# A change to a kernel

A Trainium2 kernel in raw Bass. Each change is traced through the code before it is run; then its result is given, and at the end why.

## The inputs

From the reference program:

~~~python
D_MODEL = 1024
BATCH = 1
SEQ = 1024
DEPTH = 2
DEC_BATCH = 1
DEC_SEQ = 32
PAST_LEN = 256
CHUNK = 64
N_MIXERS = 2
N_HEADS = 16
HEAD_DIM = D_MODEL // N_HEADS
PAST_CHUNKS = 8
REACH = PAST_CHUNKS * CHUNK
BAND = (PAST_CHUNKS + 1) * CHUNK
MAX_REL = 128
N_REL = 2 * MAX_REL + 1
MLP_BLOCK = 128
GMLP_WIDTH = D_MODEL
N_GROUPS = 16
GROUP_DIM = GMLP_WIDTH // N_GROUPS
D_FF = 2816
CONV_W = 3
N_A = (DEPTH + 1) // 2
N_B = DEPTH // 2
EPS = 1e-6
NEG = -1e30
kernel_name = "hybrid_chunk_band_attn_gmlp_convffn_step"
_drawn_inputs = setup_inputs
def setup_inputs(seed: int = 0) -> dict:
    key = jax.random.key(seed)
    ks = jax.random.split(key, 24)
    nrm = lambda k, shp, s: jax.random.normal(k, shp, jnp.float32) * s
    ca = min(REACH, PAST_LEN)
    return {
        "x_prompt": nrm(ks[0], (BATCH, SEQ, D_MODEL), 1.0),
        "x_sample": nrm(ks[1], (DEC_BATCH, DEC_SEQ, D_MODEL), 1.0),
        "cache_a_k": nrm(ks[2], (N_A, DEC_BATCH, ca, N_HEADS, HEAD_DIM), 1.0),
        "cache_a_v": nrm(ks[3], (N_A, DEC_BATCH, ca, N_HEADS, HEAD_DIM), 1.0),
        "state_ffn_conv": nrm(ks[4], (DEPTH, DEC_BATCH, CONV_W - 1, 2 * D_FF), 1.0),
        "ln_mix": 1.0 + nrm(ks[5], (DEPTH, D_MODEL), 0.05),
        "ln_ffn": 1.0 + nrm(ks[6], (DEPTH, D_MODEL), 0.05),
        "ln_final": 1.0 + nrm(ks[7], (D_MODEL,), 0.05),
        "a_w_qkv": nrm(ks[8], (N_A, D_MODEL, 3 * D_MODEL), D_MODEL ** -0.5),
        "a_rel_bias": nrm(ks[9], (N_A, N_HEADS, N_REL), 0.5),
        "a_w_o": nrm(ks[10], (N_A, D_MODEL, D_MODEL), D_MODEL ** -0.5),
        "b_w_in": nrm(ks[11], (N_B, D_MODEL, 2 * GMLP_WIDTH), D_MODEL ** -0.5),
        "b_v_norm": 1.0 + nrm(ks[12], (N_B, GMLP_WIDTH), 0.05),
        "b_w_s": nrm(ks[13], (N_B, N_GROUPS, MLP_BLOCK, MLP_BLOCK), MLP_BLOCK ** -0.5),
        "b_bias_s": 1.0 + nrm(ks[14], (N_B, N_GROUPS, MLP_BLOCK), 0.1),
        "b_w_out": nrm(ks[15], (N_B, GMLP_WIDTH, D_MODEL), GMLP_WIDTH ** -0.5),
        "f_w_up": nrm(ks[16], (DEPTH, D_MODEL, 2 * D_FF), D_MODEL ** -0.5),
        "f_conv_w": nrm(ks[17], (DEPTH, CONV_W, 2 * D_FF), CONV_W ** -0.5),
        "f_conv_b": nrm(ks[18], (DEPTH, 2 * D_FF), 0.02),
        "f_w_down": nrm(ks[19], (DEPTH, D_FF, D_MODEL), D_FF ** -0.5),
    }
def setup_inputs(seed=0):
    import zlib
    import numpy as np
    out = dict(_drawn_inputs(seed))
    spreads = {}
    factors = {'f_conv_b': 2.792}
    for name, (base, spread) in spreads.items():
        noise = np.random.default_rng([zlib.crc32(name.encode()), seed]).standard_normal(out[name].shape)
        drawn = base * np.exp(spread * noise) if base else spread * noise
        out[name] = __import__('jax').numpy.asarray(drawn.astype(out[name].dtype))
    for name, factor in factors.items():
        out[name] = (out[name] * factor).astype(out[name].dtype)
    return out
~~~

## The kernel

This version passes the check below. Parts that the changes do not touch are left out, as marked.

~~~python
from contextlib import ExitStack
import concourse.bass as bass
from concourse import mybir
F32 = mybir.dt.float32
F32R = mybir.dt.float32r
ALU = mybir.AluOpType
ACT = mybir.ActivationFunctionType
AX = mybir.AxisListType
P = 128
BANK = 512
EPS = 1e-6
NEG = -1e30
def build(nc, x_prompt, x_sample, cache_a_k, cache_a_v, state_ffn_conv, ln_mix, ln_ffn, ln_final,
          a_w_qkv, a_rel_bias, a_w_o, b_w_in, b_v_norm, b_w_s, b_bias_s, b_w_out,
          f_w_up, f_conv_w, f_conv_b, f_w_down,
          y_prompt, y_sample, new_k_prompt, new_v_prompt, new_k_sample, new_v_sample,
          new_gmlp_v, new_conv_prompt, new_conv_sample):
    SEQ, D = x_prompt.shape[1:]
    DEC = x_sample.shape[1]
    DEPTH = ln_mix.shape[0]
    HEADS, HD = cache_a_k.shape[3:]
    PAST = cache_a_k.shape[2]
# ... lines 23 to 25 left out
    GROUPS, MB = b_w_s.shape[1:3]
    FF = f_w_down.shape[1]
    KT = D // P
    GAP = 2
    TW = SEQ + DEC
    SMP = SEQ
    AW = TW + 2 * GAP
    CH = [(0, 352), (352, 352), (704, TW - 704)]
    NCH = len(CH)
    CONV_N = [352, 352, TW + GAP - 704]
    NB = SEQ // P
    BLOCKS = [(P * b, P) for b in range(NB)] + [(SMP, DEC)]
    CK = 64
    VAR = 3 * CK
    REV = 2 * P + CK
    PAIRS = HEADS * HD // P
    FT = FF // P
    FIT = FT // 2
    CT = 2 * FT
# ... lines 45 to 48 left out
    def sem(name):
        return ctx.enter_context(nc.semaphore(name))
    def hold(name, shape, dt=F32):
        return ctx.enter_context(nc.sbuf_tensor(name, shape, dt))
    x = hold("x", [P, KT, TW])
    gx_hi = hold("gx_hi", [P, KT, TW], F32R)
    gx_lo = hold("gx_lo", [P, KT, TW], F32R)
    rstd = hold("rstd", [P, TW])
    ident = hold("ident", [P, P])
    ones = hold("ones", [P, P])
    gains = hold("gains", [P, 5 * KT])
    taps = [hold(f"taps{i}", [P, 6, CT]) for i in range(DEPTH)]
# ... lines 61 to 63 left out
    psum = ctx.enter_context(nc.psum_tensor("psum", [P, 8, BANK], F32))
    squares = hold("squares", [P, 2, 352])
    total = hold("total", [P, TW])
    rs_col = hold("rs_col", [P, NB + 1])
    def region(*allocs):
        with ExitStack() as local:
            return [local.enter_context(nc.sbuf_tensor(*a)) for a in allocs]
    xin, par_rows = region(("xin", [P, NB + 1, D], F32), ("par_rows", [P, 7, P], F32))
    (q1, kT1, v0, v1, pA0, pB0, pA1, pB1, pT, o_hi, o_lo, q0, kT0, kc, vc, kcT, stage, bias, rel_tab, rel_rev,
     kout, neg_max, row_sum, row_inv) = region(
        ("q1", [P, SEQ + P], F32), ("kT1", [P, TW], F32), ("v0", [P, NB + 1, P], F32), ("v1", [P, NB + 1, P], F32),
        ("pA0", [P, 5 * P], F32), ("pB0", [P, 5 * P], F32), ("pA1", [P, 5 * P], F32), ("pB1", [P, 5 * P], F32),
        ("pT", [P, 3, 4 * P], F32), ("o_hi", [P, TW], F32R), ("o_lo", [P, TW], F32R),
        ("q0", [P, SEQ + P], F32), ("kT0", [P, TW], F32), ("kc", [P, 2, P], F32), ("vc", [P, 2, P], F32),
        ("kcT", [P, PAST], F32), ("stage", [P, TW], F32), ("bias", [P, 2, 2, 2 * P], F32),
# ... lines 79 to 82 left out
    (raw1, w_hi2, w_hi3, w_lo2, w_lo3, a_gate, a_val, s_gate, h_hiA, h_hiB, h_loA, h_loB,
     conv_t, prod, cur, tails, tails_row) = region(
        ("raw1", [P, 2048], F32), ("w_hi2", [P, 1024], F32R), ("w_hi3", [P, 1024], F32R),
        ("w_lo2", [P, 1024], F32R), ("w_lo3", [P, 1024], F32R),
        ("a_gate", [P, AW], F32), ("a_val", [P, AW], F32), ("s_gate", [P, TW + GAP], F32),
        ("h_hiA", [P, TW], F32R), ("h_hiB", [P, TW], F32R), ("h_loA", [P, TW], F32R), ("h_loB", [P, TW], F32R),
        ("conv_t", [P, 2, 354], F32), ("prod", [P, 2, 352], F32), ("cur", [P, 6, 2, 2], F32),
        ("tails", [P, 4, CT], F32), ("tails_row", [P, 2, P], F32))
# ... lines 91 to 101 stand in the diff
    def at_least(engine, semaphore, value):
        if not isinstance(value, int) or value > 0:
            engine.wait_ge(semaphore, value)
    passed = sem("passed")
    def stand(engine):
        engine.sem_inc(passed, 1)
    def chunk(t, c):
# ... lines 109 to 114 left out
    def linear(pe, out, hi, lo, c, norm=None, tiles=range(KT), stop=True):
        for k in tiles:
            if norm is not None:
                pe.wait_ge(Norm.lo, norm.tiles + KT * c + k + 1)
            cut = slice(k * P, (k + 1) * P)
            last = product(pe, out, (hi[:, cut], lo[:, cut]), (chunk(gx_hi[:, k, :], c), chunk(gx_lo[:, k, :], c)),
                           k == 0, k == tiles[-1] and stop)
        return last
    def psum_pair(first_bank, n):
        if n <= BANK:
            return psum[:, first_bank, :n]
        return psum[:, first_bank:first_bank + 2, :n // 2]
    class Norm:
# ... lines 128 to 143 left out
        def act_tile(self, act, c, d):
# ... lines 145 to 148 left out
            at_least(act, self.added, self.sums + k - 1)
# ... lines 150 to 153 left out
        def dve_tile(self, dve, c, d):
            if self.split:
                dve.wait_ge(self.hi, self.tiles + KT * c + d + 1)
                dve.scalar_tensor_tensor(chunk(gx_lo[:, d, :], c), chunk(x[:, d, :], c), self.gain(d),
                                         chunk(gx_hi[:, d, :], c), ALU.mult, ALU.subtract).then_inc(self.lo, 1)
# ... lines 159 to 168 left out
        COLS = ((slice(0, P), slice(0, NB)), (slice(0, DEC), slice(NB, NB + 1)))
        SPREAD = ((0, SEQ // 2, P, 6), (SEQ // 2, SEQ, P, 7), (SMP, TW, DEC, 6))
        def pe_columns(self, pe):
            pe.wait_ge(self.added, self.sums + KT * NCH)
            for b, (start, n) in enumerate(BLOCKS):
# ... lines 174 to 176 left out
        def dve_columns(self, dve):
            dve.wait_ge(self.c_sum, self.nth + 1)
            sums = psum[:, 7, :2 * (NB + 1)].rearrange("p (b i) -> p b i", i=2)
            for rows, cut in self.COLS:
                dve.tensor_scalar(rs_col[rows, cut], sums[rows, cut, 0], 1.0 / D, EPS, ALU.mult, ALU.add)\
                    .then_inc(self.c_mean, 1)
            for k, (rows, cut) in enumerate(self.COLS):
                dve.wait_ge(self.c_root, 2 * self.nth + k + 1)
                dve.reciprocal(rs_col[rows, cut], rs_col[rows, cut]).then_inc(self.c_inv, 1)
            dve.wait_ge(self.c_inv, 2 * self.nth + 2)
            for b, (start, n) in enumerate(BLOCKS):
                op = dve.tensor_scalar(total[:n, start:start + n], ident[:n, :n], rs_col[:n, b:b + 1], None, ALU.mult)
            op.then_inc(self.c_diag, 1)
        def act_roots(self, act):
            for k, (rows, cut) in enumerate(self.COLS):
                act.wait_ge(self.c_mean, 2 * self.nth + 2)
                act.activation(rs_col[rows, cut], rs_col[rows, cut], ACT.Sqrt).then_inc(self.c_root, 1)
        def pe_spread(self, pe, parts):
            for j in parts:
                a, b, n, bank = self.SPREAD[j]
# ... lines 197 to 199 left out
                pe.matmul(psum[:, bank, :b - a], ones[:n, :], total[:n, a:b], start=True, stop=True)\
                    .then_inc(self.c_spread, 1)
        def act_spread(self, act, parts):
            for j in parts:
                a, b, n, bank = self.SPREAD[j]
                act.wait_ge(self.c_spread, 3 * self.nth + j + 1)
                act.activation(rstd[:, a:b], psum[:, bank, :b - a], ACT.Copy).then_inc(self.c_ready, 1)
        def rstd_wait(self, engine, c):
            parts = max(j for j, (a, b, _, _) in enumerate(self.SPREAD) if a < CH[c][0] + CH[c][1])
            engine.wait_ge(self.c_ready, 3 * self.nth + parts + 1)
# ... lines 210 to 218 left out
    NB_COLS = [[(slice(0, P), slice(0, NB_HALF))],
               [(slice(0, P), slice(NB_HALF, NB)), (slice(0, DEC), slice(NB, NB + 1))]]
# ... lines 221 to 228 left out
    def nb_inverse(dve, g):
        dve.wait_ge(nb_sum, g + 1)
        sums = psum[:, 7, :2 * (NB + 1)].rearrange("p (b i) -> p b i", i=2)
        for rows, cut in NB_COLS[g]:
            dve.tensor_scalar(rs_col[rows, cut], sums[rows, cut, 0], 1.0 / D, EPS, ALU.mult, ALU.add)\
                .then_inc(nb_mean, 1)
        for k, (rows, cut) in enumerate(NB_COLS[g]):
            dve.wait_ge(nb_root, NB_AT[g] + k + 1)
            dve.reciprocal(rs_col[rows, cut], rs_col[rows, cut]).then_inc(nb_inv, 1)
        dve.wait_ge(nb_inv, NB_AT[g + 1])
        for b in NB_BLOCKS[g]:
            start, n = BLOCKS[b]
            op = dve.tensor_scalar(total[:n, start:start + n], ident[:n, :n], rs_col[:n, b:b + 1], None, ALU.mult)
        op.then_inc(nb_diag, 1)
    def nb_roots(act, g):
        for k, (rows, cut) in enumerate(NB_COLS[g]):
            act.wait_ge(nb_mean, NB_AT[g + 1])
            act.activation(rs_col[rows, cut], rs_col[rows, cut], ACT.Sqrt).then_inc(nb_root, 1)
    def nb_spreads(pe, parts):
        for j in parts:
            a, b, n, bank = Norm.SPREAD[j]
# ... lines 250 to 252 left out
            pe.matmul(psum[:, bank, :b - a], ones[:n, :], total[:n, a:b], start=True, stop=True).then_inc(nb_spread, 1)
    def nb_rstd(act, parts):
        for j in parts:
            a, b, n, bank = Norm.SPREAD[j]
            act.wait_ge(nb_spread, j + 1)
            act.activation(rstd[:, a:b], psum[:, bank, :b - a], ACT.Copy).then_inc(nb_ready, 1)
# ... lines 259 to 272 left out
    def x0_ready(engine, c, d):
        engine.wait_ge(x_act, min(LAST_BLOCK[c] + 1, ACT_HALVES))
        engine.wait_ge(x_dve, turned_by_dve(LAST_BLOCK[c]))
        if c == 0 and d == 0:
            engine.wait_ge(consts, 3)
            engine.wait_ge(par_done, 1)
# ... lines 279 to 286 left out
    FIRST_COLS = [[(slice(0, P), slice(0, 3))], [(slice(0, P), slice(3, 6))],
                  [(slice(0, P), slice(6, NB)), (slice(0, DEC), slice(NB, NB + 1))]]
    FIRST_AT = [0, 1, 2, 4]
    FIRST_CUT = [(0, 3 * P), (3 * P, 6 * P), (6 * P, TW)]
    def first_square(act, b):
        n = BLOCKS[b][1]
        act.wait_ge(x_in[b], 16)
        at_least(act, first_sq, b)
        junk = bias[:n, :, :, :].rearrange("p i h v -> p (i h v)")
        act.activation(junk, xin[:n, b, :], ACT.Square, accum_out=rs_col[:n, b:b + 1]).then_inc(first_sq, 1)
    def first_means(dve, g):
        dve.wait_ge(first_sq, min(3 * g + 3, NB + 1))
        for rows, cut in FIRST_COLS[g]:
            dve.tensor_scalar(rs_col[rows, cut], rs_col[rows, cut], 1.0 / D, EPS, ALU.mult, ALU.add)\
                .then_inc(first_mean, 1)
    def first_roots(act, g):
        for k, (rows, cut) in enumerate(FIRST_COLS[g]):
            act.wait_ge(first_mean, FIRST_AT[g] + k + 1)
            act.activation(rs_col[rows, cut], rs_col[rows, cut], ACT.Sqrt).then_inc(first_root, 1)
    def first_inverse(dve, g):
        for k, (rows, cut) in enumerate(FIRST_COLS[g]):
            dve.wait_ge(first_root, FIRST_AT[g] + k + 1)
            dve.reciprocal(rs_col[rows, cut], rs_col[rows, cut]).then_inc(first_inv, 1)
        dve.wait_ge(first_inv, FIRST_AT[g + 1])
        for b in range(3 * g, min(3 * g + 3, NB + 1)):
            start, n = BLOCKS[b]
            op = dve.tensor_scalar(total[:n, start:start + n], ident[:n, :n], rs_col[:n, b:b + 1], None, ALU.mult)
        op.then_inc(first_diag, 1)
    def first_spreads(pe, g):
        a, b = FIRST_CUT[g]
        pe.wait_ge(first_diag, g + 1)
        at_least(pe, first_ready, g)
        last = min(b, SEQ)
        mm = pe.matmul(psum[:, 4, :last - a], ones[:, :], total[:, a:last], start=True, stop=True)
        if b > SEQ:
            mm = pe.matmul(psum[:, 4, SEQ - a:b - a], ones[:DEC, :], total[:DEC, SEQ:b], start=True, stop=True)
# ... lines 323 to 327 left out
    def input_sp(sp):
# ... lines 329 to 336 left out
        sp.dma_start(xin[:DEC, NB, :], x_sample[0]).then_inc(x_in[NB], 16)
        for i in range(DEPTH):
# ... lines 339 to 356 left out
    def input_pool(pool):
        pool.dma_start(rel_tab[:, :], a_rel_bias[0]).then_inc(rel_in, 16)
        pool.memset(rel_rev[:, 0:P], 0.0).then_inc(rel_done, 1)
        pool.memset(ident[:, :], 0.0).then_inc(consts, 1)
        pool.wait_ge(consts, 1)
        pool.affine_select(out=ident[:, :], in_=ident[:, :], compare_op=ALU.not_equal, fill=1.0, base=0,
# ... lines 363 to 368 left out
    def turn_block(pe, b):
        n = BLOCKS[b][1]
        pe.wait_ge(x_in[b], 16)
        for half in range(2):
            if half == 0:
                at_least(pe, x_act, min(b - 1, ACT_HALVES))
            if b >= 2 and (half == 1 or b - 2 >= ACT_HALVES):
                pe.wait_ge(x_dve, turned_by_dve(b - 2))
            for j in range(4):
                d = 4 * half + j
                last = pe.transpose(psum[:, half + 2 * (b % 2), j * P:j * P + n],
                                    xin[:n, b, d * P:(d + 1) * P], ident[:n, :n])
            last.then_inc(x_turned, 1)
    def turned(b, half):
        start, n = BLOCKS[b]
        src = psum[:, half + 2 * (b % 2), :].rearrange("p (j n) -> p j n", j=4)[:, :, :n]
        return x[:, 4 * half:4 * half + 4, start:start + n], src
    def turn_params(pe, i):
        pe.wait_ge(consts, 2)
        if i == 0:
            pe.wait_ge(gains_in, 16 * 3)
            pe.transpose(psum[:, 5, :5 * KT], par_rows[:5 * KT, 0, :], ident[:5 * KT, :5 * KT]).then_inc(par_turned, 1)
            return
        pe.wait_ge(par_in, 16 * 4 * DEPTH)
# ... lines 393 to 397 left out
    def copy_params(act, i):
        act.wait_ge(par_turned, i + 1)
        if i == 0:
            dst, src = gains[:, :], psum[:, 5, :5 * KT]
        else:
            dst, src = taps[i - 1][:, :, :].rearrange("p j t -> p (j t)"), psum[:, 5, :6 * CT]
        act.activation(dst, src, ACT.Copy).then_inc(par_done, 1)
# ... lines 405 to 450 left out
    def input_dve(dve):
        def block(b):
            for half in range(0 if b >= ACT_HALVES else 1, 2):
                dve.wait_ge(x_turned, 2 * b + half + 1)
                dve.tensor_copy(*turned(b, half)).then_inc(x_dve, 1)
# ... lines 456 to 515 left out
    k_out = sem("k_out")
    v_out = sem("v_out")
    STEPS = NB + 1
    BURST = NCH * KT
    HEAD_ROWS = [slice(0, CK), slice(CK, P)]
# ... lines 521 to 568 left out
    def load_bias(sp, t, par):
        for h, half in enumerate(HEAD_ROWS):
            src = bass.AP(bias_scratch.tensor, 2 * CK * REV * t + P - 1, [[REV - 1, CK], [CK * REV, 2], [1, VAR]])
            sp.dma_start(bias[half, par, :, CK * h:CK * h + VAR], src).then_inc(bias_in, 16)
# ... lines 573 to 609 left out
    def load_units(sp, units):
        for n in units:
# ... lines 612 to 617 left out
            src, raw = unit_src(n), unit_raw(n)
            if src.shape[0] != P:
                src = src.rearrange("(k p) n -> p k n", p=P)
                raw = raw.rearrange("p (k n) -> p k n", k=KT)
            sp.dma_start(raw, src).then_inc(unit_loaded(n)[0], 16)
    def attention_read(engine):
        engine.wait_ge(o_out, ALL)
        engine.wait_ge(k_out, 32 * PAIRS)
        engine.wait_ge(v_out, 32 * PAIRS)
    def load_unit(sp, n_mod, count, src):
# ... lines 628 to 631 left out
        if src.shape[0] != P:
            src = src.rearrange("(k p) n -> p k n", p=P)
            raw = raw.rearrange("p (k n) -> p k n", k=KT)
        sp.dma_start(raw, src).then_inc(at_raw[n_mod], 16)
# ... lines 636 to 645 left out
    def attention_pool(pool):
# ... lines 647 to 649 left out
        for q in q_tok:
            pool.memset(q[:, TW:], 0.0).then_inc(q_zero, 1)
        pool.wait_ge(q_zero, 2)
        pool.memset(bias[HEAD_ROWS[0], :, :, VAR:], NEG).then_inc(bias_zero, 1)
        pool.wait_ge(bias_zero, 1)
        pool.memset(bias[HEAD_ROWS[1], :, :, :CK], 0.0).then_inc(bias_zero, 1)
# ... lines 656 to 658 left out
        def store_v(t):
            pool.dma_start(new_v_prompt[0, 0].rearrange("(b p) h e -> p b (h e)", p=P)[:, :, P * t:P * (t + 1)],
                           v_tok[t % 2][:, NB - 4:NB, :]).then_inc(v_out, 16)
            pool.dma_start(new_v_sample[0, 0].rearrange("p h e -> p (h e)")[:, P * t:P * (t + 1)],
                           v_tok[t % 2][:DEC, NB, :]).then_inc(v_out, 16)
        def store_k(t):
            pool.dma_start(new_k_prompt[0, 0].rearrange("(b p) h e -> p b (h e)", p=P)[:, :, P * t:P * (t + 1)],
                           kout[:, :4, :]).then_inc(k_out, 16)
            pool.dma_start(new_k_sample[0, 0].rearrange("p h e -> p (h e)")[:, P * t:P * (t + 1)],
                           kout[:DEC, 4, :]).then_inc(k_out, 16)
# ... lines 669 to 705 left out
    def extra_pe(pe, e, par_next, bank):
        out = psum[:, bank, :]
        for j, b in enumerate(e[1:] if e[0] != "kc" else (0, 1)):
            if e[0] == "kc":
                last = pe.transpose(out[:, P * j:P * (j + 1)], kc[:, b, :], ident[:, :])
            else:
                start, n = BLOCKS[b]
                src = stage if e[0] == "v" else kT[par_next]
                last = pe.transpose(out[:n, P * j:P * (j + 1)], src[:, start:start + n], ident[:, :])
        last.then_inc(kv_turned, 1)
    def extra_act(act, e, par_next, bank):
        out = psum[:, bank, :]
        if e[0] == "kc":
            dst, src = kcT[:, :], out[:, :PAST]
        else:
            first, n, m = e[1], BLOCKS[e[1]][1], len(e) - 1
            src = out[:n, :P * m].rearrange("p (b n) -> p b n", n=P)
            dst = v_tok[par_next][:n, first:first + m, :] if e[0] == "v" else kout[:n, first - 4:first - 4 + m, :]
        act.activation(dst, src, ACT.Copy).then_inc(kv_copied, 1)
# ... lines 725 to 746 left out
    def attention_pe(pe):
        for o in range(5, STEPS):
# ... lines 749 to 751 left out
            if o == 6:
                pe.wait_ge(par_done, 1 + DEPTH)
# ... lines 754 to 825 left out
        def filler(d, tiles):
            n = WO + d
            if tiles[0] == 0:
                if d == 0:
                    pe.wait_ge(lin_out, STEPS * PAIRS)
# ... lines 831 to 839 left out
        def short(d):
# ... lines 841 to 844 left out
            cut = slice(P * d, P * (d + 1))
            product(pe, psum[:, d, :CH[0][1]], (w_hi[n % 2][:, cut], w_lo[n % 2][:, cut]),
                    (chunk(gx_hi[:, LAST, :], 0), chunk(gx_lo[:, LAST, :], 0)), True, True).then_inc(wo_done, 1)
        half = KT // 2
# ... lines 849 to 886 left out
    def attention_act(act, norm):
# ... lines 888 to 896 left out
        def copy(g, groups):
            s = g % STEPS
            m = rows_of(s)
            for i in groups:
# ... lines 901 to 903 left out
                dst, src = (v[:rows].rearrange("p (i n) -> p i n", n=P)[:, :2 * len(group), :m]
                            for v in (pT[:, i, :], psum[:, GROUP_BANK[i], :]))
                act.activation(dst, src, ACT.Copy).then_inc(t_copied, 1)
# ... lines 907 to 923 left out
        for g in range(ALL + 2):
# ... lines 925 to 936 left out
            elif t == LAST and s == 0:
                act.wait_ge(qkv_done, STEPS * PAIRS)
# ... lines 939 to 945 left out
            if g < ALL and extra_at(g):
# ... lines 947 to 949 left out
                elif s == 6:
                    act.wait_ge(k_out, 32 * (t + 1))
# ... lines 952 to 973 left out
    def qkv_out(dve, u, c, bank, par):
        start, n = CH[c]
        src, r = psum[:, bank, :n], rstd[:, start:start + n]
        if u < 2:
            dst = chunk((stage, kT[par])[u], c)
            dve.tensor_tensor(dst, src, r, ALU.mult).then_inc(lin_out, 1)
        else:
            dve.scalar_tensor_tensor(chunk(q_tok[par], c), src, SCALE, r, ALU.mult, ALU.mult).then_inc(lin_out, 1)
    def attention_dve(dve, norm):
# ... lines 983 to 990 left out
        def maxima(g):
# ... lines 992 to 1005 left out
            if masked(s):
                dve.memset(psum[HEAD_ROWS[1], 0:4:2, :CK], NEG).then_inc(biased, 1)
# ... lines 1008 to 1017 left out
        def scale(g):
# ... lines 1019 to 1023 left out
            for h in range(2):
                p = probs[g % 2][h][:m, :n]
                dve.tensor_scalar(p, p, row_inv[:m, h:h + 1], None, ALU.mult).then_inc(p_done, 1)
# ... lines 1027 to 1069 left out
    class Ffn:
# ... lines 1071 to 1092 left out
        tails_out = sem("ffn_tails_out")
# ... lines 1094 to 1108 left out
        def sp(self, sp, region_free, next_load):
# ... lines 1110 to 1131 left out
            for i, dst in enumerate((new_conv_prompt, new_conv_sample)):
                sp.dma_start(dst[self.layer, 0].rearrange("j (t p) -> (j t) p", p=P), tails_row[:2 * CT, i, :])\
                    .then_inc(self.tails_out, 16)
# ... lines 1135 to 1161 left out
        def pe(self, pe, banks_free, beside=lambda e, n: None):
            ring = RING
            def iteration(it, first, last):
                done = self.done + it
                for o, (u, c) in enumerate(self.items(first)):
# ... lines 1167 to 1187 left out
                for n in range(DOWN):
# ... lines 1189 to 1199 left out
                    cut = slice(P * d, P * (d + 1))
                    for i in range(2):
                        mm = product(pe, psum[:, n % ring, :CH[c][1]], (f_hi[2 + i][:, cut], f_lo[2 + i][:, cut]),
# ... lines 1203 to 1209 left out
            for i in range(2):
                pe.transpose(psum[:2 * CT, 6, P * i:P * (i + 1)], tails[:, 2 * i:2 * i + 2, :].rearrange("p j t -> p (j t)"),
                             ident[:, :]).then_inc(self.tails_turned, 1)
        def pieces(self, c):
            start, n = CH[c]
            whole = [(start, start + n, start + GAP)]
            return whole if c < NCH - 1 else [(start, SEQ, start + GAP), (SMP, TW, SMP + 2 * GAP)]
        def act(self, act, next_split, beside=lambda e, n: None):
# ... lines 1218 to 1224 left out
            def iteration(it, first, last):
                done = self.done + it
                items = self.items(first)
                for o, (u, c) in enumerate(items):
# ... lines 1229 to 1286 left out
        def dve(self, dve, next_split, beside=lambda e, n: None):
# ... lines 1288 to 1295 left out
            def iteration(it, first, last):
                done = self.done + it
                items = self.items(first)
                for o, (u, c) in enumerate(items):
# ... lines 1300 to 1313 left out
                    for a, b, at in self.pieces(c):
                        mm = dve.tensor_tensor(a_buf[g][:, at:at + b - a], psum[:, o % RING, a - start:b - start],
                                               rstd[:, a:b], ALU.mult)
# ... lines 1317 to 1324 left out
                    dve.scalar_tensor_tensor(t, a_buf[g][:, start + 1:start + 1 + m], cur[:, 1, g, i:i + 1], t,
                                             ALU.mult, ALU.add).then_inc(self.conv1, 1)
                    dve.wait_ge(self.conv1, UP * done + o + 1)
                    dve.scalar_tensor_tensor(t, a_buf[g][:, start:start + m], cur[:, 0, g, i:i + 1], t,
                                             ALU.mult, ALU.add).then_inc(self.conv, 1)
                    if g == 1:
# ... lines 1331 to 1333 left out
                        for a, b, at in self.pieces(c):
                            cut = slice(at - GAP, at - GAP + b - a)
                            mm = dve.tensor_tensor(prod[:, k_par(c, i), a - start:b - start],
                                                   conv_t[:, o % 2, cut.start - start:cut.stop - start],
                                                   s_gate[:, cut], ALU.mult)
# ... lines 1339 to 1342 left out
                at_least(dve, self.added, DOWN * done)
# ... lines 1344 to 1364 left out
        def pool(self, pool, region_free):
# ... lines 1366 to 1371 left out
            def iteration(it, first, last):
                done = self.done + it
                last_of = [self.items(first).index((u, NCH - 1)) + 1 for u in range(4)]
                at_least(pool, self.conv, UP * done)
# ... lines 1376 to 1383 left out
                for u in range(4):
# ... lines 1385 to 1391 left out
                    for r, col in enumerate((SEQ, AW - 2)):
# ... lines 1393 to 1410 left out
    v_added = sem("v_added")
    ws_in = sem("ws_in")
    bs_in = sem("bs_in")
    ws_turned = sem("ws_turned")
    ws_copied = sem("ws_copied")
    g_zero = sem("g_zero")
# ... lines 1417 to 1422 left out
    mix_done = sem("mix_done")
# ... lines 1424 to 1428 left out
    gv_out = sem("gv_out")
    HALF = CK
# ... lines 1431 to 1440 left out
    def g_splits(act, dve, i, o, last=False):
        if o == 1 and not (isinstance(i, int) and i == 0):
            if act is not None:
                at_least(act, g_out, OUT6 * i)
            g_split(act, dve, i, 1)
        if o == 4 and not last:
            if act is not None:
                act.wait_ge(g_out, OUT6 * i + NCH)
            g_split(act, dve, i + 1, 0)
    def g_sp(sp, region_free):
        def load(src):
# ... lines 1452 to 1458 stand in the diff
            sp.dma_start(bs[HALF * h:HALF * (h + 1), :, :], src).then_inc(bs_in, 16)
        sp.dma_start(gain_v[:, :], bass.AP(b_v_norm.tensor, 0, [[0, P], [1, D]])).then_inc(bs_in, 16)
        for i in range(1, SETS):
            sp.wait_ge(g_lo, 2 * i)
            load(b_w_in[0, :, D + 2 * P * i:D + 2 * P * (i + 1)])
        with sp.Fori(SETS, 2 * SETS) as i:
            sp.wait_ge(g_lo, 2 * i)
# ... lines 1466 to 1474 stand in the diff
            load(b_w_out[0, :, bass.ds(2 * P * (i - 2 * SETS), 2 * P)])
    def g_sp_first(sp):
        sp.wait_ge(ffn[0].w_lo, WEIGHTS * FIT)
        sp.dma_start(raw0[:, :].rearrange("p (k n) -> p k n", k=KT),
                     b_w_in[0, :, D:D + 2 * P].rearrange("(k p) n -> p k n", p=P)).then_inc(g_raw, 16)
    def mixing(turn, mix):
        for b in range(NB + 3):
# ... lines 1482 to 1493 left out
    def g_pe(pe, norm):
        def outputs(i, wait, norm=None):
# ... lines 1496 to 1502 left out
        def first(o, u, c):
            pe.wait_ge(Ffn.added, DOWN * FIT - RING + o + 1)
            if o == 2:
                norm.pe_columns(pe)
            if o == 4:
                pe.wait_ge(Ffn.tails_row, 2)
# ... lines 1509 to 1511 left out
        outputs(0, first, norm)
        with pe.Fori(1, SETS) as i:
            outputs(i, lambda o, u, c: None)
        pe.wait_ge(ws_in, 16)
        pe.wait_ge(Norm.c_ready, 3 * norm.nth + 3)
        for j in range(GROUPS // 4):
# ... lines 1518 to 1524 stand in the diff
        for b, (start, n) in enumerate(BLOCKS):
            mm = pe.matmul(psum[:n, 7, 2 * b:2 * b + 2], total[:, start:start + n], ones[:, 0:2], start=True, stop=True)
        mm.then_inc(v_sum, 1)
        pe.wait_ge(g_free, RING + OUT6 * SETS)
        pe.wait_ge(gelu_done, OUT6 * SETS)
        def turn(b):
            start, n = BLOCKS[b]
            at_least(pe, vt_copied, b - 1)
            for d in range(KT):
                mm = pe.transpose(psum[:n, 2 * (b % 2) + d // 4, P * (d % 4):P * (d % 4 + 1)],
                                  vT[:, d, start:start + n], ident[:, :])
            mm.then_inc(vt_turned, 1)
# ... lines 1537 to 1550 stand in the diff
            outputs(i, lambda o, u, c: None)
        with pe.Fori(2 * SETS, 3 * SETS) as i:
            outputs(i, lambda o, u, c: pe.wait_ge(gs_lo, KT * (c + 1)))
    def g_act(act, norm, norm_out):
        def v_set(i, first):
            for o in range(OUT6):
                u, c = divmod(o, NCH)
# ... lines 1558 to 1567 left out
                dst = chunk(vT, c)[:, 2 * i + u, :] if isinstance(i, int) else chunk(vT, c)[:, bass.ds(2 * i + u, 1), :]
                src = gm_t[:, o % 2, :n] if isinstance(i, int) else gm_t[:, o % 2:o % 2 + 1, :n]
                act.activation(dst, src, ACT.Gelu).then_inc(gelu_done, 1)
                if first and o < 2:
                    act.wait_ge(Norm.added, norm.sums + NCH * KT)
                else:
                    act.wait_ge(v_added, OUT6 * i + o - 1)
# ... lines 1575 to 1582 left out
        for j in range(GROUPS // 4):
            act.wait_ge(ws_turned, j + 1)
            act.activation(wsT[:, 4 * j:4 * j + 4, :].rearrange("p g n -> p (g n)"), psum[:, 6 + j % 2, :],
                           ACT.Copy).then_inc(ws_copied, 1)
        act.wait_ge(v_mean, 2)
        act.activation(rc_v[:, :NB], rc_v[:, :NB], ACT.Sqrt).then_inc(v_root, 1)
        act.activation(rc_v[:DEC, NB:], rc_v[:DEC, NB:], ACT.Sqrt).then_inc(v_root, 1)
        def u_output(i, o):
# ... lines 1591 to 1593 left out
            act.activation(gm_t[:, o % 2, :n], gm_t[:, o % 2, :n], ACT.Gelu).then_inc(gelu_done, 1)
        def gated_hi(c, tiles):
            for d in tiles:
# ... lines 1597 to 1601 left out
                act.activation(chunk(gx_hi[:, d, :], c), chunk(vT[:, d, :], c), ACT.Copy).then_inc(gs_hi, 1)
# ... lines 1603 to 1615 left out
        act.wait_ge(v_added, NCH * KT)
# ... lines 1617 to 1631 left out
    def g_dve(dve, norm, norm_out):
        def to_buffer(i, o):
            start, n = CH[o % NCH]
            dve.wait_ge(g_out, OUT6 * i + o + 1)
            dve.tensor_tensor(gm_t[:, o % 2, :n], psum[:, o, :n], rstd[:, start:start + n], ALU.mult).then_inc(g_free, 1)
        def v_set(i, first):
            for o in range(OUT6):
# ... lines 1639 to 1645 left out
                elif o == 0:
                    dve.wait_ge(ws_in, 16)
# ... lines 1648 to 1650 left out
            v_set(i, False)
        dve.wait_ge(v_sum, 1)
        sums = psum[:, 7, :2 * (NB + 1)].rearrange("p (b i) -> p b i", i=2)
        for rows, cut in ((slice(0, P), slice(0, NB)), (slice(0, DEC), slice(NB, NB + 1))):
            dve.tensor_scalar(rc_v[rows, cut], sums[rows, cut, 0], 1.0 / D, EPS, ALU.mult, ALU.add).then_inc(v_mean, 1)
        for k, (rows, cut) in enumerate(((slice(0, P), slice(0, NB)), (slice(0, DEC), slice(NB, NB + 1)))):
            dve.wait_ge(v_root, k + 1)
# ... lines 1658 to 1678 stand in the diff
                                       bs[:, 4 * bank:4 * bank + 4, :n], ALU.add)
            mm.then_inc(mix_added, 1)
        mixing(turn, mix)
        def u_output(i, o):
            g_splits(None, dve, i, o)
            dve.wait_ge(gated, OUT6 * (i - SETS) + o + 1)
            to_buffer(i, o)
        def gated_lo(c, tiles):
            for d in tiles:
                dve.wait_ge(gs_hi, KT * c + d + 1)
                dve.tensor_tensor(chunk(gx_lo[:, d, :], c), chunk(vT[:, d, :], c), chunk(gx_hi[:, d, :], c),
# ... lines 1690 to 1712 left out
    def g_pool(pool, norm, norm_out, region_free):
        for c in range(NCH):
            norm.pool(pool, c)
        def sums(i, first):
            for o in range(OUT6):
                u, c = divmod(o, NCH)
                k = OUT6 * i + o
                sq = squares[:, o % 2, :CH[c][1]]
                pool.wait_ge(v_squared, k + 1)
                if first and u == 0:
                    pool.wait_ge(Norm.c_ready, 3 * norm.nth + 3)
                    pool.tensor_copy(chunk(total, c), sq).then_inc(v_added, 1)
                else:
# ... lines 1726 to 1740 stand in the diff
            for o in range(OUT6):
                u, c = divmod(o, NCH)
                pool.wait_ge(gelu_done, OUT6 * i + o + 1)
                tile = chunk(vT, c)[:, bass.ds(2 * (i - SETS) + u, 1), :]
                pool.tensor_tensor(tile, tile, gm_t[:, o % 2:o % 2 + 1, :CH[c][1]], ALU.mult).then_inc(gated, 1)
        def next_sums(i, first):
            for o in range(OUT6):
# ... lines 1748 to 1770 left out
    Y_COLS = [(slice(0, P), slice(0, EARLY)), (slice(0, P), slice(EARLY, NB)), (slice(0, DEC), slice(NB, NB + 1))]
# ... lines 1772 to 1778 left out
    def y_turn(pe, b):
        start, n = BLOCKS[b]
        if b < 3:
            pe.wait_ge(Ffn.added, DEPTH * DOWN * FIT - RING + 2 * b + 2)
        else:
            pe.wait_ge(y_done, b - 2)
        if b == EARLY:
            pe.wait_ge(Ffn.added, DEPTH * DOWN * FIT)
        for d in range(KT):
            mm = pe.transpose(psum[:n, 2 * (b % 3) + d // 4, P * (d % 4):P * (d % 4 + 1)],
                              x[:, d, start:start + n], ident[:, :])
        mm.then_inc(y_turned, 1)
    def y_roots(act, group):
        for k, (rows, cut) in enumerate(Y_GROUPS[group][1]):
            act.wait_ge(y_mean, group + k + 1)
            act.activation(rs_col[rows, cut], rs_col[rows, cut], ACT.Sqrt).then_inc(y_root, 1)
    def y_means(dve, group):
        dve.wait_ge(y_sum, group + 1)
        sums = psum[:, 7, :2 * (NB + 1)].rearrange("p (b i) -> p b i", i=2)
        for rows, cut in Y_GROUPS[group][1]:
            dve.tensor_scalar(rs_col[rows, cut], sums[rows, cut, 0], 1.0 / D, EPS, ALU.mult, ALU.add)\
                .then_inc(y_mean, 1)
    def y_inverse(dve, group):
        for k, (rows, cut) in enumerate(Y_GROUPS[group][1]):
            dve.wait_ge(y_root, group + k + 1)
            dve.reciprocal(rs_col[rows, cut], rs_col[rows, cut]).then_inc(y_rstd, 1)
        dve.wait_ge(y_rstd, group + len(Y_GROUPS[group][1]))
    def y_block(dve, b):
        n = BLOCKS[b][1]
        dve.wait_ge(y_turned, b + 1)
        at_least(dve, y_out[b % 3], 16 * (b // 3))
        for i in range(2):
            cut = slice(BANK * i, BANK * (i + 1))
            mm = dve.scalar_tensor_tensor(y_tile[b % 3][:n, cut], psum[:n, 2 * (b % 3) + i, :], rs_col[:n, b:b + 1],
                                          final_g[:n, cut], ALU.mult, ALU.mult)
# ... lines 1814 to 1846 left out
    def final_sp_first(sp):
        sp.wait_ge(ffn[1].w_lo, WEIGHTS * (2 * FIT - 1) + 4)
        sp.dma_start(final_g[:, :], bass.AP(ln_final.tensor, 0, [[0, P], [1, D]])).then_inc(fg_in, 16)
    def final_sp(sp):
        store_blocks(sp, range(NB + 1))
    def attention_over(engine):
        engine.wait_ge(at_added, WO_DONE)
        attention_read(engine)
    def unit_buffers_over(engine):
        engine.wait_ge(at_lo, UNITS)
    def w_o_banks_free(pe, o):
        if o < 4:
            pe.wait_ge(at_added, C0_DONE)
        else:
            pe.wait_ge(t_copied, T_PAIR * PAIRS)
    def ffn0_over(engine):
        engine.wait_ge(ffn[0].added, DOWN * FIT)
# ... lines 1864 to 1870 stand in the diff
    norm_d = Norm(3, 3, None)
    norm_e = Norm(4, 4, lambda e, c, d: e.wait_ge(ffn[1].added, DOWN * (2 * FIT - 1) + KT * c + d + 1), split=False)
    ffn.append(Ffn(0, norm_b, norm_c))
    ffn.append(Ffn(1, norm_d, norm_e))
    block = ctx.enter_context(nc.Block())
    @block.sync
    def _(sp):
        input_sp(sp)
        attention_sp(sp)
        sp.wait_ge(at_lo, RAW1_UNIT)
        ffn[0].sp_first(sp)
        ffn[0].sp(sp, unit_buffers_over, g_sp_first)
        g_sp(sp, ffn0_over)
        sp.wait_ge(g_lo, 2 * 3 * SETS)
# ... lines 1885 to 1891 stand in the diff
    def _(pool):
        input_pool(pool)
        attention_pool(pool)
        ffn[0].pool(pool, attention_over)
        g_pool(pool, norm_c, norm_d, ffn0_over)
        ffn[1].pool(pool, gmlp_over)
        for c in range(NCH):
# ... lines 1899 to 1920 left out
    def _(dve):
        dve.sem_inc(Ffn.free, RING)
# ... lines 1923 to 1930 left out
INPUTS = ["x_prompt", "x_sample", "cache_a_k", "cache_a_v", "state_ffn_conv", "ln_mix", "ln_ffn", "ln_final",
          "a_w_qkv", "a_rel_bias", "a_w_o", "b_w_in", "b_v_norm", "b_w_s", "b_bias_s", "b_w_out",
          "f_w_up", "f_conv_w", "f_conv_b", "f_w_down"]
def kernel(**inputs):
# ... lines 1935 to 1951 left out
    for i, shape in enumerate(shapes):
# ... lines 1953 to 1956 left out
~~~

## The check

Each version is built for the chip and then run in the instruction-level simulator with its race detector on. The run must end, and the outputs must be finite and agree with the reference within bounds. A version can fail by a data race, a semaphore race, a deadlock, NaN or inf, wrong values, a read of memory that it has not written, or a refusal by the build. The simulator fills memory that was never written with NaN and refuses most reads of bytes that still belong to an earlier tile.

## Change 1, to the kernel above

~~~diff
--- before.py
+++ after.py
@@ -91,11 +91,10 @@
     a_buf, h_hi, h_lo = [a_gate, a_val], [h_hiA, h_hiB], [h_loA, h_loB]
     final_g, y2 = region(("final_g", [P, D], F32), ("y2", [P, D], F32))
     y_tile = [raw0[:, :D], raw0[:, D:], y2[:, :]]
-    vT, vt0, vt1, wsT, bs, gain_v, gm_t, rc_v = region(
-        ("vT", [P, KT, TW], F32), ("vt0", [P, KT, 2, P], F32), ("vt1", [P, KT, 2, P], F32),
+    vT, ws_raw, v_n, wsT, bs, gain_v, gm_t, rc_v = region(
+        ("vT", [P, KT, TW], F32), ("ws_raw", [P, GROUPS, P], F32), ("v_n", [P, 2, D], F32),
         ("wsT", [P, GROUPS, P], F32), ("bs", [P, KT, P], F32), ("gain_v", [P, D], F32),
         ("gm_t", [P, 2, 352], F32), ("rc_v", [P, NB + 1], F32))
-    v_pad = [vt0, vt1]
     f_hi, f_lo = w_hi + [w_hi2, w_hi3], w_lo + [w_lo2, w_lo3]
     bias_scratch = nc.dram_tensor("bias_scratch", [HEADS, CK, REV], F32, kind="Internal").ap()
     o_scratch = nc.dram_tensor("o_scratch", [2, PAIRS - 1, P, TW], F32R, kind="Internal").ap()
@@ -1452,7 +1451,7 @@
             sp.dma_start(raw0[:, :].rearrange("p (k n) -> p k n", k=KT), src.rearrange("(k p) n -> p k n", p=P))\
                 .then_inc(g_raw, 16)
         region_free(sp)
-        sp.dma_start(vt0[:, :, :, :].rearrange("p k h n -> p (k h) n"), b_w_s[0].rearrange("g p q -> p g q"))\
+        sp.dma_start(ws_raw[:, :, :], b_w_s[0].rearrange("g p q -> p g q"))\
             .then_inc(ws_in, 16)
         for h in range(2):
             src = bass.AP(b_bias_s.tensor, h * P, [[0, HALF], [2 * P, KT], [1, P]])
@@ -1466,9 +1465,7 @@
             stand(sp)
             load(b_w_in[0, :, bass.ds(2 * P * (i - SETS), 2 * P)])
         sp.wait_ge(vt_copied, NB + 1)
-        for h in range(2):
-            sp.dma_start(new_gmlp_v[0, 0].rearrange("t (k h e) -> t k h e", h=2, e=HALF)[:, :, h, :],
-                         v_pad[NB % 2][:DEC, :, h, HALF * h:HALF * (h + 1)]).then_inc(gv_out, 16)
+        sp.dma_start(new_gmlp_v[0, 0], v_n[:DEC, NB % 2, :]).then_inc(gv_out, 16)
         with sp.Fori(2 * SETS, 3 * SETS) as i:
             sp.wait_ge(g_lo, 2 * i)
             stand(sp)
@@ -1518,7 +1515,7 @@
             at_least(pe, ws_copied, j - 1)
             for k in range(4):
                 g = 4 * j + k
-                mm = pe.transpose(psum[:, 6 + j % 2, P * k:P * (k + 1)], vt0[:, g // 2, g % 2, :], ident[:, :])
+                mm = pe.transpose(psum[:, 6 + j % 2, P * k:P * (k + 1)], ws_raw[:, g, :], ident[:, :])
             mm.then_inc(ws_turned, 1)
         pe.wait_ge(v_added, NCH * KT)
         pe.wait_ge(ws_copied, GROUPS // 4)
@@ -1537,14 +1534,16 @@
         def mix(b):
             n = BLOCKS[b][1]
             if b == 0:
-                pe.wait_ge(g_zero, 3)
+                pe.wait_ge(g_zero, 1)
             pe.wait_ge(vt_copied, b + 1)
             at_least(pe, mix_added, b - 1)
             for d in range(KT):
-                for h in range(2):
-                    mm = pe.matmul(psum[:, 4 + 2 * (b % 2) + d // 4, P * (d % 4):P * (d % 4) + n],
-                                   v_pad[b % 2][:n, d, h, :], wsT[:n, 2 * d + h, :n], start=(h == 0), stop=(h == 1))
-            mm.then_inc(mix_done, 1)
+                for h, half in enumerate(HEAD_ROWS):
+                    mm = pe.matmul(psum[half, 4 + 2 * (b % 2) + d // 4, P * (d % 4):P * (d % 4) + n],
+                                   v_n[:n, b % 2, P * d + HALF * h:P * d + HALF * (h + 1)], wsT[:n, 2 * d + h, :n],
+                                   start=True, stop=True)
+                    if d == KT - 1:
+                        mm.then_inc(mix_done, 1)
         mixing(turn, mix)
         pe.wait_ge(mix_added, NB + 1)
         with pe.Fori(SETS, 2 * SETS) as i:
@@ -1658,21 +1657,18 @@
             dve.reciprocal(rc_v[rows, cut], rc_v[rows, cut]).then_inc(v_rstd, 1)
         dve.wait_ge(v_rstd, 2)
         dve.wait_ge(bs_in, 48)
-        dve.wait_ge(g_zero, 2)
         def turn(b):
             n = BLOCKS[b][1]
             dve.wait_ge(vt_turned, b + 1)
-            at_least(dve, mix_done, b - 1)
+            at_least(dve, mix_done, 2 * (b - 1))
             for bank in range(2):
-                src = psum[:n, 2 * (b % 2) + bank, :].rearrange("p (k h e) -> p k h e", h=2, e=HALF)
-                g = gain_v[:n, :].rearrange("p (k h e) -> p k h e", h=2, e=HALF)[:, 4 * bank:4 * bank + 4]
-                for h in range(2):
-                    mm = dve.scalar_tensor_tensor(v_pad[b % 2][:n, 4 * bank:4 * bank + 4, h, HALF * h:HALF * (h + 1)],
-                                                  src[:, :, h, :], rc_v[:n, b:b + 1], g[:, :, h, :], ALU.mult, ALU.mult)
+                cut = slice(BANK * bank, BANK * (bank + 1))
+                mm = dve.scalar_tensor_tensor(v_n[:n, b % 2, cut], psum[:n, 2 * (b % 2) + bank, :], rc_v[:n, b:b + 1],
+                                              gain_v[:n, cut], ALU.mult, ALU.mult)
             mm.then_inc(vt_copied, 1)
         def mix(b):
             start, n = BLOCKS[b]
-            dve.wait_ge(mix_done, b + 1)
+            dve.wait_ge(mix_done, 2 * (b + 1))
             for bank in range(2):
                 src = psum[:, 4 + 2 * (b % 2) + bank, :].rearrange("p (k n) -> p k n", n=P)[:, :, :n]
                 mm = dve.tensor_tensor(vT[:, 4 * bank:4 * bank + 4, start:start + n], src,
@@ -1726,15 +1722,12 @@
                     pool.wait_ge(v_added, k - NCH + 1)
                     pool.tensor_tensor(chunk(total, c), chunk(total, c), sq, ALU.add).then_inc(v_added, 1)
         sums(0, True)
-        pool.wait_ge(ws_in, 16)
-        pool.memset(vt1[:, :, :, :], 0.0).then_inc(g_zero, 1)
         with pool.Fori(1, SETS) as i:
             sums(i, False)
+        pool.wait_ge(v_added, NCH * KT)
         pool.wait_ge(ws_copied, GROUPS // 4)
-        pool.memset(vt0[:, :, :, :], 0.0).then_inc(g_zero, 1)
-        pool.wait_ge(g_zero, 2)
         pool.memset(wsT[CK:, :, :CK], 0.0).then_inc(g_zero, 1)
-        pool.wait_ge(g_zero, 3)
+        pool.wait_ge(g_zero, 1)
         pool.sem_inc(gated, 2)
         pool.wait_ge(mix_added, NB + 1)
         with pool.Fori(SETS, 2 * SETS) as i:
@@ -1864,7 +1857,7 @@
         engine.wait_ge(ffn[0].tails_out, 32)
     def gmlp_over(engine):
         engine.wait_ge(gs_lo, NCH * KT)
-        engine.wait_ge(gv_out, 32)
+        engine.wait_ge(gv_out, 16)
     ffn = []
     norm_b = Norm(1, 2, lambda e, c, d: e.wait_ge(at_added, x_added(c, d)))
     norm_c = Norm(2, 1, lambda e, c, d: e.wait_ge(ffn[0].added, DOWN * (FIT - 1) + KT * c + d + 1))
@@ -1885,7 +1878,7 @@
         ffn[1].sp_first(sp)
         ffn[1].sp(sp, gmlp_over, final_sp_first)
         final_sp(sp)
-        for semaphore, stores in ((k_out, 2 * PAIRS), (v_out, 2 * PAIRS), (gv_out, 2), (Ffn.tails_out, 2 * DEPTH),
+        for semaphore, stores in ((k_out, 2 * PAIRS), (v_out, 2 * PAIRS), (gv_out, 1), (Ffn.tails_out, 2 * DEPTH),
                                   (y_out[0], 3), (y_out[1], 3), (y_out[2], 3)):
             sp.wait_ge(semaphore, 16 * stores)
     @block.gpsimd
~~~

### Trace

1. Hunks in order.
 - Region: `vt0`, `vt1` [P,KT,2,P] become `ws_raw` [P,GROUPS,P] and `v_n` [P,2,D]; `v_pad` goes.
 - `g_sp`: the `b_w_s` load targets `ws_raw`.
 - `new_gmlp_v`: two DMAs become one from `v_n[:DEC, NB % 2, :]`.
 - `g_pe` transposes: source `ws_raw[:, g, :]`.
 - `g_pe` `mix`: `g_zero` 3 becomes 1; accumulating pairs become two single matmuls into `psum[half, ...]`; `mix_done` rises by 2 per block.
 - `g_dve`: the `g_zero` wait is removed, `turn` writes `v_n` in two 512-column pieces, and the `mix_done` thresholds are doubled.
 - `g_pool`: two memsets and the `ws_in` wait are removed; a `v_added` wait is added; `g_zero` ends at 1.
 - `gmlp_over` and the final wait: `gv_out` 32 becomes 16.

2. Space and placement. `vt0` held 8·2·128·4 = 8192 bytes per partition; `ws_raw` holds 16·128·4 = 8192. `vt1` held 8192; `v_n` holds 2·1024·4 = 8192. Every later offset in the region is unchanged, so no space question arises.

3. Weight load. The source "g p q -> p g q" is [128,16,128], matching `ws_raw[:, :, :]`. The PE reads `ws_raw[:, g, :]` with g = 4j+k, 0 to 15, after `pe.wait_ge(ws_in, 16)`. The old `vt0[:, g // 2, g % 2, :]` named the same flat slot g. Nothing writes `ws_raw` afterwards. Closed.

4. Who writes `v_n` first, and is the region free then? `vt1` used to be cleared by pool after `ws_in`. Now the first writer is DVE in `turn(0)`. `v_n` starts 33792+8192 = 41984 bytes into the region. Unpadded, the FFN region reaches 41512 at the end of `h_hiA`, so `v_n` lies over `h_hiB`, `h_loA` and the start of `h_loB`. These must be finished with. `g_sp` runs `region_free(sp)`, whose `ffn0_over` waits for `ffn[0].added` at `DOWN * FIT` and `tails_out` at 32, before it issues the `ws_in` and `bs_in` DMAs. DVE executes `dve.wait_ge(bs_in, 48)` just ahead of `turn`, and `vt_turned` comes from a PE that has itself waited for `ws_in`. Both chains order the new write behind the FFN reads. The attention tensors at those bytes were released earlier, through `attention_over` and the FFN itself.

5. Are all elements of `v_n` read by the PE written, now that no memset exists? For b = 0, `turn` writes rows :128 of slot 0, columns 0:512 and 512:1024. `mix(0)` reads columns P·d + 64h to P·d + 64h + 64; over d = 0..7 and h = 0,1 that is 0:1024 on rows :128. For b = 8, rows :32 of slot 0 are written and rows :32 are read. Rows 32 and up keep block 6 but are not read. The PE waits `vt_copied >= b + 1`; the increment sits on the second of two DVE instructions, and the Trainium skill's PSUM page calls that engine's queue strict FIFO. Both pieces are in.

6. Channel order in `turn`. The PE places tile d's transpose in bank 2(b%2)+d//4, columns P(d%4) onward, so bank i holds channels 512i to 512i+511. The DVE pairs it with `gain_v[:n, cut]`, cut = 512i to 512i+512, and writes the same columns. `gain_v` is the broadcast [P,D] gain in channel order. Shapes are [n,512] throughout. One tensor input is in PSUM and one in SBUF; `rc_v` and `gain_v` both start at partition 0. Legal and right.

7. The mixing result. Before, h = 0 supplied 64 channels and 64 zero columns, h = 1 the complement, and they accumulated. Output partition 64h+e therefore received only v channel 128d+64h+e times `wsT[:, 2d+h, :]`. Now `psum[half]` receives exactly that product. Take d = 5, h = 1: columns 704:768, group 11, partitions 64:128, bank 4+2(b%2)+1, columns 128 to 128+n. This agrees with `vT[:, 5]`. For b = 8, K = 32 and N = 32; both halves write the columns that DVE reads by `[:, :, :n]`.

8. Legality and written bits. The outputs start at partition 0 or 64 with M = 64, which are valid column-tile starts by the Trainium skill's TensorE page. All operands are F32 and start at partition 0 in SBUF. Can `start=True` at h = 1 destroy the result of h = 0? The Trainium skill's PSUM page says that only bits are cleared, over the bank and the quadrants written. Nothing accumulates onto a cleared group, because every matmul is a group alone. The page's ban on simultaneous writes concerns different row tiles; the two halves share their rows and differ in column tile.

9. `mix_done` counts. At d = 7 both h = 0 and h = 1 increment, since the `if` is inside the h loop. After block b the count is 2(b+1): 2, 4, ..., 18. DVE `mix(0)` waits for 2, `mix(4)` for 10, `mix(8)` for 18. DVE `turn(b)` needs the readers of slot b%2 gone, namely `mix(b-2)`: threshold 2(b-1), so 2 at b = 2, 8 at b = 5, 14 at b = 8. At b = 1 it is 0 and skipped. Could block b+1's first increment stand in for block b's second? The Trainium skill states that MATMULs complete in program order, and the PE is the only printed incrementer. The thresholds demand the same block completions as before, so no new cycle arises either. The inside of `mixing` is left out, but its turn and mix relation is unaltered.

10. PSUM reuse. `mix(b)` uses banks 4,5 or 6,7; `at_least(pe, mix_added, b - 1)` releases the pair two blocks back. Bank 7's sums were read by DVE before `turn(0)`, hence before `vt_copied` 1. Banks 6 and 7 of the weight turns were released by `pe.wait_ge(ws_copied, GROUPS // 4)`. Banks 4 and 5 were released by the `g_free` and `gelu_done` waits.

11. Pool and `g_zero`. The sequence is `sums` for four sets, `v_added >= 24` (6 per set × 4 = 24 = NCH·KT), `ws_copied >= 4`, memset of `wsT[CK:, :, :CK]`, `g_zero` to 1, wait for 1. The printed waits on `g_zero` are 1 (PE) and 1 (pool), so neither can hang. Does pool touch the region before the removed `ws_in` wait would have held it? Its first region write is now the `wsT` memset, behind `ws_copied`, which follows the PE's `ws_in` wait. The PE reads `wsT` in `mix` only after `g_zero` 1.

12. Did DVE's removed `g_zero` 2 protect anything else? It ordered `vt0` writes behind the weight transposes and the clearing; `v_n` does not overlap `ws_raw`. For `gm_t`, `u_output` waits on `gated`, and `pool.sem_inc(gated, 2)` follows `v_added` 24 and the `g_zero` wait, so that hand-over remains.

13. Output DMA. SP waits `vt_copied` 9 (NB+1) and reads `v_n[:32, 0, :]`, [32,1024], which is block 8's slot. No later `turn` overwrites it. One DMA gives `gv_out` 16; `gmlp_over` waits for 16 and the end for 16·1. The region's next users pass `gmlp_over`. Other uses of `gv_out`, `g_zero` or `mix_done` could only be in left-out lines; none is printed.

14. Weighing. No fault emerges. The riskiest new access is DVE's first write to `v_n` over former FFN bytes with no pool memset ahead; `dve.wait_ge(bs_in, 48)`, behind `region_free(sp)`, closes it. The half-partition matmuls give the same sums without padding, and the doubled counts match. The forecast is that the version passes.

Verdict before the run: it passes the check (chance of passing: 91 in 100).

### Result

The version passed the check. It also gave the right result on a Trainium2 chip.

## Why change 1 passed

A near version failed with a data race:

~~~text
RaceCondition: Serialization hazard (Pool instruction with Q7 core 4 writing SBUF partitions 64-79 then Pool instruction with Q7 core 0 writing SBUF partitions 64-79): the earlier instruction is Pool instruction #339 and engine Pool is only synchronized with Pool instructions through #337 when the current instruction issues; two Q7 cores both reading, or both writing, the same 16 SBUF partitions at the same time can corrupt data and hang the Pool engine (seen on trn2 hardware). Make the Pool engine wait for the earlier instruction's completion before it issues the current one.
Earlier instruction:
[cut]
~~~

From that version to this one:

~~~diff
--- before.py
+++ after.py
@@ -1725,4 +1725,5 @@
         with pool.Fori(1, SETS) as i:
             sums(i, False)
+        pool.wait_ge(v_added, NCH * KT)
         pool.wait_ge(ws_copied, GROUPS // 4)
         pool.memset(wsT[CK:, :, :CK], 0.0).then_inc(g_zero, 1)
~~~

The weakest place is Pool's `pool.memset(wsT[CK:, :, :CK], 0.0)`. It starts at partition 64. The rule comes from the message: Q7 cores are counted from the operand's start, so core 0 writes 64-79 there. The `sums` instructions on `total` start at partition 0, so core 4 writes 64-79. Both writing those 16 partitions at once is the hazard, whatever the bytes; the GPSIMD page adds that consecutive Pool instructions are no barrier between cores.

In `sums`, `pool.wait_ge(v_added, k - NCH + 1)` waits for only 21 at k = 23, leaving the last additions possibly in flight. `ws_copied` counts ACT copies of transposed weights and does not wait for them. The added `pool.wait_ge(v_added, NCH * KT)` demands 24, one per `sums` instruction on `total` (three copies and 21 additions) over four sets of six, so all have finished.

The near version lacks only that line. Its message has #339 (core 4) unsynchronised, with Pool known only through #337; the printed part of the message names neither instruction, but the one added line waits only for the `sums` instructions and stands ahead of the memset, and core 0 writing 64-79 needs a start at partition 64, so #339 is one of the last `sums` additions and the current instruction is the `wsT` memset.

The old kernel put the `vt0` memset, starting at partition 0, between them and then `pool.wait_ge(g_zero, 2)`. Each core runs its shares in order, so that wait covered the additions too. After the memset, `pool.wait_ge(g_zero, 1)` guards the return to start 0.

The trace in hindsight. The forecast was right. The real risk was passed over, though: step 11 counts `v_added >= 24` correctly, but asks only about reaching the region early and hanging, not why the wait was added. Step 1 lists two memsets and the `ws_in` wait as removed and omits `pool.wait_ge(g_zero, 2)`; no step then asks what that wait protected on Pool. Step 14 ranks `v_n` as the riskiest access, while the near run failed at Pool's change of start partition. The pass settles, for the simulator, the doubts on half-partition outputs, the doubled `mix_done` counts and `v_n` reuse; the chip result was right as well. Step 9 rested partly on `mixing`, whose body is left out, and step 13 on unprinted uses.

To carry over. When a change removes Pool instructions or waits ahead of a Pool instruction whose operand starts at another partition, map the Q7 cores from each operand's start and check that a completion wait or an explicit drain covers every earlier Pool instruction that shares the same 16 partitions with it through a different core, both reading or both writing.
